# A change to a kernel

A Trainium2 kernel in raw Bass. Each change is traced through the code before it is run; then its result is given, and at the end why.

## The inputs

From the reference program:

~~~python
D_MODEL = 1024
BATCH = 1
SEQ = 2048
DEPTH = 1
CHUNK = 64
N_META = 16
HEAD_DIM = 64
A_HEADS = 8
A_KV_HEADS = 2
A_WINDOW = 128
A_WINDOW_CHUNKS = A_WINDOW // CHUNK
B_HEADS = 8
B_KV_RANK = 128
IDX_HEADS = 8
IDX_DIM = 64
TOPK_MAX = 256
B_Q_BLOCK = 64
D_FF = -(-8 * D_MODEL // (3 * 256)) * 256
DEEPNORM_ALPHA = (2 * DEPTH) ** 0.25
DEEPNORM_BETA = (8 * DEPTH) ** -0.25
A_Q = A_HEADS * HEAD_DIM
A_KV = A_KV_HEADS * HEAD_DIM
B_Q = B_HEADS * HEAD_DIM
IN_COLS = (A_Q, A_KV, A_KV, B_Q, B_KV_RANK, IDX_HEADS * IDX_DIM, IDX_DIM, IDX_HEADS, 2 * D_MODEL)
IN_WIDTH = sum(IN_COLS)
kernel_name = "hybrid_swa_sink_dsa_gated_deepnorm"
_drawn_inputs = setup_inputs
def setup_inputs(seed: int = 0) -> dict:
    key = jax.random.key(seed)
    ks = jax.random.split(key, 24)
    def nrm(k, shape, scale):
        return jax.random.normal(k, shape, jnp.float32) * scale
    beta = DEEPNORM_BETA
    return {
        "x": nrm(ks[0], (BATCH, SEQ, D_MODEL), 1.0),
        "meta_tokens": nrm(ks[1], (N_META, D_MODEL), 1.0),
        "ln0_g": 1.0 + nrm(ks[2], (D_MODEL,), 0.02),
        "ln0_b": nrm(ks[3], (D_MODEL,), 0.02),
        "w_in": nrm(ks[4], (DEPTH, D_MODEL, IN_WIDTH), D_MODEL ** -0.5),
        "b_gate": nrm(ks[5], (DEPTH, 2 * D_MODEL), 0.02),
        "kv_norm_g": 1.0 + nrm(ks[6], (DEPTH, B_KV_RANK), 0.02),
        "w_uk": nrm(ks[7], (DEPTH, B_HEADS, B_KV_RANK, HEAD_DIM), B_KV_RANK ** -0.5),
        "w_uv": nrm(ks[8], (DEPTH, B_HEADS, B_KV_RANK, HEAD_DIM), B_KV_RANK ** -0.5),
        "k_idx_g": 1.0 + nrm(ks[9], (DEPTH, IDX_DIM), 0.02),
        "k_idx_b": nrm(ks[10], (DEPTH, IDX_DIM), 0.02),
        "sinks": nrm(ks[11], (DEPTH, A_HEADS), 0.5),
        "w_o_a": nrm(ks[12], (DEPTH, A_Q, D_MODEL), A_Q ** -0.5 * beta),
        "w_o_b": nrm(ks[13], (DEPTH, B_Q, D_MODEL), B_Q ** -0.5 * beta),
        "w_out": nrm(ks[14], (DEPTH, D_MODEL, D_MODEL), D_MODEL ** -0.5 * beta),
        "ln1_g": 1.0 + nrm(ks[15], (DEPTH, D_MODEL), 0.02),
        "ln1_b": nrm(ks[16], (DEPTH, D_MODEL), 0.02),
        "w_ff_gate": nrm(ks[17], (DEPTH, D_MODEL, D_FF), D_MODEL ** -0.5),
        "w_ff_up": nrm(ks[18], (DEPTH, D_MODEL, D_FF), D_MODEL ** -0.5),
        "w_ff_down": nrm(ks[19], (DEPTH, D_FF, D_MODEL), D_FF ** -0.5 * beta),
        "ln2_g": 1.0 + nrm(ks[20], (DEPTH, D_MODEL), 0.02),
        "ln2_b": nrm(ks[21], (DEPTH, D_MODEL), 0.02),
    }
def setup_inputs(seed=0):
    import zlib
    import numpy as np
    out = dict(_drawn_inputs(seed))
    spreads = {}
    factors = {'meta_tokens': 8.0,
     'b_gate': 8.0,
     'kv_norm_g': 8.0,
     'k_idx_g': 5.134,
     'k_idx_b': 6.364,
     'sinks': 8.0,
     'ln1_g': 2.748,
     'ln1_b': 2.729,
     'ln2_g': 2.953,
     'ln2_b': 2.749}
    for name, (base, spread) in spreads.items():
        noise = np.random.default_rng([zlib.crc32(name.encode()), seed]).standard_normal(out[name].shape)
        drawn = base * np.exp(spread * noise) if base else spread * noise
        out[name] = __import__('jax').numpy.asarray(drawn.astype(out[name].dtype))
    for name, factor in factors.items():
        out[name] = (out[name] * factor).astype(out[name].dtype)
    return out
~~~

## The kernel

This version passes the check below. Parts that the changes do not touch are left out, as marked.

~~~python
from contextlib import ExitStack
import concourse.bass as bass
from concourse import mybir
ALU = mybir.AluOpType
ACT = mybir.ActivationFunctionType
AX = mybir.AxisListType.X
F32 = mybir.dt.float32
F32R = mybir.dt.float32r
I32 = mybir.dt.int32
BF16 = mybir.dt.bfloat16
P = 128
D = 1024
# ... lines 13 to 23 left out
NG = SEQ // GROUP
TPG = GROUP // P
# ... lines 26 to 125 left out
def project_and_select(nc, x, meta_tokens, ln0_g, ln0_b, w_in, b_gate, kv_norm_g, k_idx_g, k_idx_b, h0, proj, v_nat, h_kept, c_kept, dist_kept, late_score, w_uk, wuk_t):
    c_nat_kept, c_hi_kept, c_lo_kept = c_kept
    with Scope(nc, "pj") as s:
# ... lines 129 to 370 left out
        with Scope(nc, "se") as a:
# ... lines 372 to 436 left out
            with nc.Block() as block:
# ... lines 438 to 657 left out
                def _(pe):
# ... lines 659 to 674 left out
                    def piece(u, c):
# ... lines 676 to 712 left out
                    for n in range(FIRST_STEP, LAST_STEP + 1):
# ... lines 714 to 717 left out
                        for u, c in pieces[:len(pieces) // 2]:
                            piece(u, c)
# ... lines 720 to 723 left out
                        for u, c in pieces[len(pieces) // 2:]:
                            piece(u, c)
# ... lines 726 to 1758 left out
def mix_and_ffn(nc, proj, attn, h0, h1_turned_d, h1_nat, comb, f_kept, down_comb, w_o_a, w_o_b, w_out, ln1_g, ln1_b, w_gate, w_up, w_down,
                ln2_g, ln2_b, out, outer):
    with Scope(nc, "ff") as s:
# ... lines 1762 to 1878 left out
        with nc.Block() as block:
            @block.sync
            def _(sp):
# ... lines 1882 to 1919 left out
                        sp.dma_start(dst[:, 2 * u:2 * u + 2, :], src).then_inc(job_loaded[i % 2], 16)
                def store_job(i):
                    kind, p, k = JOBS[i]
                    src = job_m[i % 2] if i < TPG else job_f
                    to = comb[p] if kind == "h" else down_comb
                    sp.wait_ge(job_done, i + 1 + START)
                    sp.dma_start(to[:, :, k, :].rearrange("t p c -> p t c"), src).then_inc(job_stored[i % 2], 16)
                def load_h(piece):
                    p, q, e = piece // (2 * NQ), piece // 2 % NQ, piece % 2
                    if piece >= 2:
                        sp.wait_ge(h_lo_ready, piece - 1 + START)
                    if piece == 0:
                        sp.wait_ge(nat_stored, 16 * (NG - 1) + START)
                        sp.wait_ge(h1_stored, (NG - 1) * 32 * TPG + START)
                        jobs_stored(TPG)
                    if piece == 2 * NQ:
                        jobs_stored(LATE_JOBS)
                    sp.dma_start(hstage[e], h_source(p, q, e)).then_inc(h_loaded[e], 16)
                def load_raw(j):
                    it, m = divmod(j, 2)
                    if j >= 3:
                        sp.wait_ge(f_lo_ready, f_step((j - 3) // 2, NQ - 1, (j - 3) % 2) + 1 + START)
                    elif j < 2:
                        jobs_stored(TPG)
                    else:
                        for u in range(2):
                            sp.wait_ge(lo_ready[u], KT * NG + START)
                    c = it % NI * 2 * P
                    sp.dma_start(raw_f[j % 3], (w_up if m else w_gate).rearrange("(k p) c -> p k c", p=P)[:, :, c:c + 2 * P]).then_inc(raw_loaded[j % 3], 16)
                def store_feature(it, at, c):
                    sp.wait_ge(feat_ready, 4 * it + at + 1 + START)
                    p, k = divmod(it, NI)
                    sp.dma_start(f_kept[p, DOWN.index(("A11", "A22", "A12")[c])][:, k, :], quadrant(it, c)).then_inc(feat_stored[c], 16)
                def store_sum(it, j):
                    sp.wait_ge(fsum_ready, 4 * it + j + 1 + START)
                    p, k = divmod(it, NI)
                    sp.dma_start(f_kept[p, DOWN.index(FSUMS[j])][:, k, :], fsums[:, j, :]).then_inc(fsum_stored[j], 16)
                def load_product(n):
                    if n >= SLOTS:
                        sp.wait_ge(a_lo_ready, (n - SLOTS + 1) * NI + START)
                    sp.dma_start(f_q[n % SLOTS][:, :, :], f_kept[n // NQ, n % NQ]).then_inc(fq_loaded[n % SLOTS], 16)
                def features_kept(its):
                    for c in range(3):
                        sp.wait_ge(feat_stored[c], 16 * its + START)
                    for j in range(4):
                        sp.wait_ge(fsum_stored[j], 16 * its + START)
                def load_b(d):
                    p, q, k = of_step(d)
                    if d >= RING:
                        sp.wait_ge(b_lo_ready, d - RING + 1 + START)
                    else:
                        sp.wait_ge(f_lo_ready, f_step(NPASS * NI - 2, NQ - 1, 1) + 1 + START)
                    if d == 0:
                        jobs_stored(len(JOBS))
                    sp.dma_start(b_raw[:, d % RING, :], b_source(q, k)).then_inc(b_loaded[d % RING], 16)
                def load_resid(p, h):
                    sp.dma_start(resid[h].rearrange("p a d -> p (a d)"), h1_nat[2 * p + h]).then_inc(resid_loaded[h], 16)
                load_w_o(0, 0)
                load_w_o(0, 1)
                load_gates(0, 0)
                load_gates(0, 1)
                for n, v in enumerate((ln1_g, ln1_b)):
                    sp.dma_start(ln[n][:, :], v.to_broadcast([P, D])).then_inc(ln_loaded, 16)
                for g in range(NG):
                    for n in range(2 if g == 0 else 0, KT):
                        if g == NG - 1 and n == 4:
                            store_job(TPG - 1)
                        load_w_o(g, n)
                        if n % 2:
                            load_gates(g, n - 1)
                            load_gates(g, n)
                    for c in range(KT):
                        load_w_out(g, c)
                        if g == 2 and c % 2:
                            load_job(c // 2)
                            if c >= 3:
                                store_job(c // 2 - 1)
                        if g == NG - 1 and c == 1:
                            load_raw(0)
                            load_raw(1)
# ... lines 2000 to 2008 stand in the diff
                    if it == 0 and r in (0, 2, 4, 6):
                        load_h(6 + r)
                        load_h(7 + r)
                    if r in (8, 9, 10, 11) and it:
                        store_sum(it - 1, r - 8)
                    if r == 6:
                        store_feature(it, 0, 0)
                    if r == 13:
                        store_feature(it, 1, 2)
                        store_feature(it, 2, 1)
                    if (p, i) in job_of:
                        if r == 3:
                            load_job(JOBS.index(job_of[p, i]))
                        if r == 11:
                            store_job(JOBS.index(job_of[p, i]))
                    if i == NI - 1 and p + 1 < NPASS and r in (1, 3, 5, 7, 9, 11):
                        load_h(2 * NQ * (p + 1) + r - 1)
                        load_h(2 * NQ * (p + 1) + r)
                    if i == 0 and p and r == 0:
                        load_h(2 * NQ * p + 12)
                        load_h(2 * NQ * p + 13)
                    if r == 10 and 2 * it + 3 < 2 * NPASS * NI:
                        load_raw(2 * it + 3)
                    if r == 11 and 2 * it + 4 < 2 * NPASS * NI:
                        load_raw(2 * it + 4)
                    if it == NPASS * NI - 1:
                        if r in (5, 7, 12, 13):
                            n = (5, 7, 12, 13).index(r)
                            if n == 0:
                                features_kept(NI)
                            sp.wait_ge(product_ready, f_step(it, (1, 2, 4, 5)[n], 1) + 1 + START)
                            load_product(n)
                        if r == 8:
                            for d in range(RING):
                                load_b(d)
                sp.wait_ge(product_ready, F_STEPS + START)
                load_product(SLOTS - 1)
                for d in range(D_STEPS):
                    p, q, k = of_step(d)
                    n = NQ * p + q
                    if d + RING < D_STEPS:
                        load_b(d + RING)
                    if d in (1, 2):
                        store_sum(NPASS * NI - 1, 2 * d - 2)
                        store_sum(NPASS * NI - 1, 2 * d - 1)
                    if d == 3:
                        features_kept(NPASS * NI)
                        sp.wait_ge(nat_stored, 16 * NG + START)
                        load_resid(0, 0)
                        load_resid(0, 1)
                    if k == 4 and SLOTS <= n + 4 < NPASS * NQ:
                        load_product(n + 4)
                    if p == 1 and q == 0 and k == 4:
                        sp.wait_ge(out_stored[0], 16 * TPG + START)
                        load_resid(1, 0)
                    if p == 1 and q == 2 and k == 0:
                        sp.wait_ge(out_stored[1], 16 * TPG + START)
                        load_resid(1, 1)
                for h in range(2):
                    sp.wait_ge(out_stored[h], 16 * TPG * NPASS + START)
            @block.gpsimd
            def _(pool):
                pool.memset(half[:, :], -0.5)
                make_identity(nc, pool, ident, const_ready)
                pool.drain()
                def low_part(u, use):
                    pool.wait_ge(hi_ready[u], use + 1 + START)
                    pool.tensor_tensor(w_lo[u], raw[u], f32(w_hi[u]), ALU.subtract).then_inc(lo_ready[u], 1)
                def low_mix(g, n):
                    pool.wait_ge(mix_hi_ready, KT * g + n + 1 + START)
                    pool.tensor_tensor(mix_lo[:, n, :], mixed[n % 2], f32(mix_hi[:, n, :]), ALU.subtract).then_inc(mix_lo_ready, 1)
                def inverse_root(stage, a):
                    pool.wait_ge(var_ready, TPG * stage + a + 1 + START)
                    pool.tensor_tensor(rstd[:, a:a + 1], var_eps[:, a:a + 1], half[:, :], ALU.pow).then_inc(rstd_ready, 1)
                def combine(i):
                    t = job_m[i % 2] if i < TPG else job_f
                    b11, b21, b12, b22 = [t[:, c, :] for c in range(4)]
                    pool.wait_ge(job_loaded[i % 2], 32 * (i // 2 + 1) + START)
                    pool.tensor_tensor(b11, b12, b11, ALU.subtract)
                    pool.drain()
# ... lines 2089 to 2139 left out
            def _(act):
# ... lines 2141 to 2178 left out
                def store_h1(g):
                    act.wait_ge(h1_ready, TPG * (g + 1) + START)
                    act.dma_start(h1_nat[g], resid[g % 2].rearrange("p a d -> p (a d)")).then_inc(nat_stored, 16)
                def high_h(piece):
                    p, q, e = piece // (2 * NQ), piece // 2 % NQ, piece % 2
                    act.wait_ge(h_loaded[e], 16 * (piece // 2 + 1) + START)
                    if p:
                        act.wait_ge(product_ready, f_step(NI * p - 1, q, 1) + 1 + START)
                    elif q < 3:
                        act.wait_ge(att_lo_ready, KT * NG + START)
                        act.wait_ge(w_used[1], use1(NG - 1, KT - 1) + 1 + START)
                    elif q < 6:
                        act.wait_ge(w_used[1], use1(NG - 1, 2 * KT - 1) + 1 + START)
                    else:
                        act.wait_ge(mix_lo_ready, KT * NG + START)
                        act.wait_ge(h1_stored, (NG - 1) * 32 * TPG + START)
                    act.activation(hop[q][0][:, 2 * e:2 * e + 2, :], hstage[e], ACT.Copy).then_inc(h_hi_ready, 1)
                def high_weight(step):
                    it, q, m = split_step(step)
                    if q in (0, 1, 5):
                        j = 2 * it + m
                        act.wait_ge(raw_loaded[j % 3], 16 * (j // 3 + 1) + START)
                    else:
                        act.wait_ge(sum_ready[m], 4 * it + {"S1": 1, "S3": 2, "S2": 3, "S4": 4}[PRODUCTS[q]] + START)
                    if step >= RING:
                        act.wait_ge(product_ready, step - RING + 1 + START)
                    act.activation(ring[:, step % RING, 0, :].rearrange("p (k c) -> p k c", c=P), f_operand(it, q, m), ACT.Copy).then_inc(f_hi_ready, 1)
                def snapshot(step):
                    it, q, m = split_step(step)
                    act.wait_ge(product_ready, step + 1 + START)
                    if it:
                        act.wait_ge(feat_ready, (4 * it - 1 if q == 0 else 4 * it if q == 2 else 4 * it + 1) + START)
                    elif q == 4:
                        act.wait_ge(feat_ready, 1 + START)
                    act.activation(snap[:, 2 * m + (q == 2), :], bank[:, Z + m, :], ACT.Copy).then_inc(snapped, 1)
                def silu(it, nth, c):
                    if c == 0:
                        if it == 1:
                            act.wait_ge(nat_stored, 16 * NG + START)
                        elif it:
                            act.wait_ge(feat_stored[c], 16 * (it - 1) + START)
                            act.wait_ge(fsum_ready, 4 * (it - 1) + START)
                    elif it:
                        if c < 3:
                            act.wait_ge(feat_stored[c], 16 * it + START)
                        act.wait_ge(fsum_ready, 4 * it + START)
                    elif c == 3:
                        act.wait_ge(h1_stored, 32 * TPG * NG + START)
                    if nth == 2:
                        act.wait_ge(product_ready, f_step(it, 5, 0) + 1 + START)
                        src = bank[:, Z, :]
                    else:
                        act.wait_ge(corner_ready, 6 * it + {0: 1, 1: 3, 3: 5}[nth] + START)
                        src = snap[:, int(nth == 3), :]
                    act.activation(quadrant(it, c), src, ACT.Silu).then_inc(silu_ready, 1)
                def high_a(d):
                    p, q, k = of_step(d)
                    n = NQ * p + q
                    act.wait_ge(fq_loaded[n % SLOTS], 16 * (n // SLOTS + 1) + START)
                    if d < RING:
                        act.wait_ge(f_lo_ready, F_STEPS + START)
                    else:
                        act.wait_ge(d_used, d - RING + 1 + START)
                    act.activation(a_ring[:, d % RING, 0, :], d_operand(n, k), ACT.Copy).then_inc(a_hi_ready, 1)
                def high_b(d):
                    act.wait_ge(b_loaded[d % RING], 16 * (d // RING + 1) + START)
                    if d < RING:
                        act.wait_ge(product_ready, F_STEPS - RING + d + 1 + START)
                    else:
                        act.wait_ge(d_used, d - RING + 1 + START)
                    act.activation(ring[:, d % RING, 0, :], b_raw[:, d % RING, :], ACT.Copy).then_inc(b_hi_ready, 1)
                def store_out(p, h, a):
                    act.wait_ge(h2_ready, TPG * (2 * p + h) + a + 1 + START)
                    row = (2 * p + h) * GROUP + a * P
                    act.dma_start(out[0, row:row + P, :], resid[h][:, a, :]).then_inc(out_stored[h], 16)
                load_att(0)
                high_part(0, use1(0, 0), loaded1(0, 0))
                for k in range(KT):
                    high_att(0, k)
                    if k == 1:
                        high_part(1, use1(0, 1), loaded1(0, 1))
                load_h0(0)
                for g in range(NG):
                    for n in range(KT):
                        high_block(g, n + 2)
                        a = turned_behind(g, n)
                        if a is not None:
                            turned_h1(g - 1, a)
# ... lines 2267 to 2287 stand in the diff
                    if step and step <= F_STEPS and split_step(step - 1)[1] in (0, 2, 4):
                        snapshot(step - 1)
                    if it == 0 and r in (1, 3, 5, 7):
                        high_h(5 + r)
                        high_h(6 + r)
                    if r == 0 and it:
                        silu(it - 1, 3, 3)
                    if r == 4 and step < F_STEPS:
                        silu(it, 0, 0)
                    if r == 11:
                        silu(it, 2, 2)
                        silu(it, 1, 1)
                    if LEAD + 1 <= step + LEAD < F_STEPS and step + LEAD >= RING:
                        high_weight(step + LEAD)
                    if it == 0 and r - 1 in LAST_TURNS:
                        turned_h1(NG - 1, LAST_TURNS[r - 1])
                    if it == 0 and r == 12:
                        store_h1(NG - 1)
                        for n, v in enumerate((ln2_g, ln2_b)):
                            act.dma_start(ln[n][:, :], v.to_broadcast([P, D])).then_inc(ln_loaded, 16)
                    if i == NI - 1 and p + 1 < NPASS and r >= 3 and r % 2:
                        high_h(2 * NQ * (p + 1) + r - 3)
                        high_h(2 * NQ * (p + 1) + r - 2)
                    if p and i == 0 and p < NPASS and r == 1:
                        high_h(2 * NQ * p + 12)
                        high_h(2 * NQ * p + 13)
                    if F_STEPS - LEAD <= step < F_STEPS:
                        high_b(step - F_STEPS + LEAD)
                        high_a(step - F_STEPS + LEAD)
                for d in range(D_STEPS):
                    p, q, k = of_step(d)
                    if d + LEAD < D_STEPS:
                        high_b(d + LEAD)
                        high_a(d + LEAD)
                    if q == NQ - 1 and k - 2 in NORM_AT:
                        store_out(p, 0, NORM_AT.index(k - 2))
                    if p and q == 0 and k - 2 in NORM_AT:
                        store_out(p - 1, 1, NORM_AT.index(k - 2))
                for a in range(TPG):
                    store_out(NPASS - 1, 1, a)
            @block.vector
            def _(dve):
                def low_att(g, k):
                    dve.wait_ge(att_hi_ready, KT * g + k + 1 + START)
                    dve.tensor_tensor(att_lo[:, k, :], att[:, k, :], f32(att_hi[:, k, :]), ALU.subtract).then_inc(att_lo_ready, 1)
                def mix(g, n):
                    u = n % 2
                    pair, i = pair_at["mix", g, n]
                    dve.wait_ge(gates_loaded[u], 32 * (4 * g + n // 2 + 1) + START)
                    dve.wait_ge(w_used[u], use1(g, n) + 1 + START)
                    dve.tensor_tensor(part_a, bank[:, 2 * pair, :], gates[u][:, 0, :], ALU.mult)
                    dve.tensor_tensor(part_b, bank[:, 2 * pair + 1, :], gates[u][:, 1, :], ALU.mult)
                    dve.drain()
                    dve.sem_inc(gates_used[u], 1)
                    dve.sem_inc(pair_free[pair], 1)
                    if KT * g + n >= 2:
                        dve.wait_ge(mix_lo_ready, KT * g + n - 1 + START)
                    dve.tensor_tensor(mixed[u], part_a, part_b, ALU.add).then_inc(mix_ready, 1)
                    dve.drain()
                def add1(g):
                    dve.wait_ge(h0_loaded, 16 * (g + 1) + START)
                    for a in range(TPG):
                        dve.wait_ge(sums_ready, TPG * g + a + 1 + START)
                        for b in range(2):
                            part = resid[g % 2][:, a, b * GROUP:b * GROUP + GROUP]
                            last = dve.scalar_tensor_tensor(out=part, in0=part, scalar=ALPHA, in1=bank[:, 2 * a + b, :], op0=ALU.mult, op1=ALU.add)
                        last.then_inc(pair_free[a], 1)
                        dve.drain()
                def normalize(stage, tile, a, done):
                    for b in range(2):
                        dve.bn_stats(stats[:, a, b, :], tile[:, a, b * 512:b * 512 + 512])
                    dve.drain()
                    dve.bn_aggr(mean_var[:, a, :], stats[:, a, :, :])
                    dve.drain()
                    dve.tensor_scalar(var_eps[:, a:a + 1], mean_var[:, a, 1:2], 1e-5, None, ALU.add).then_inc(var_ready, 1)
                    dve.scalar_tensor_tensor(out=tile[:, a, :], in0=tile[:, a, :], scalar=mean_var[:, a, 0:1], in1=ln[0][:, :],
                                             op0=ALU.subtract, op1=ALU.mult)
                    dve.drain()
                    dve.wait_ge(rstd_ready, TPG * stage + a + 1 + START)
                    dve.scalar_tensor_tensor(out=tile[:, a, :], in0=tile[:, a, :], scalar=rstd[:, a:a + 1], in1=ln[1][:, :],
                                             op0=ALU.mult, op1=ALU.add).then_inc(done, 1)
                    dve.drain()
                def low_h(piece):
                    q, e = piece // 2 % NQ, piece % 2
                    dve.wait_ge(h_hi_ready, piece + 1 + START)
                    dve.tensor_tensor(hop[q][1][:, 2 * e:2 * e + 2, :], hstage[e], f32(hop[q][0][:, 2 * e:2 * e + 2, :]), ALU.subtract).then_inc(h_lo_ready, 1)
                def weight_sums(it, m):
                    j = 2 * it + m
                    b = raw_f[j % 3]
                    a11, a21, a22 = b[:, 0:4, 0:P], b[:, 0:4, P:2 * P], b[:, 4:8, P:2 * P]
                    s1 = sum1[:, m, :].rearrange("p (k c) -> p k c", c=P)
                    dve.wait_ge(raw_loaded[j % 3], 16 * (j // 3 + 1) + START)
                    if it:
                        dve.wait_ge(f_lo_ready, f_step(it - 1, 3, m) + 1 + START)
                    dve.tensor_tensor(s1, a21, a22, ALU.add).then_inc(sum_ready[m], 1)
                    dve.drain()
                    dve.tensor_tensor(a21, a11, a21, ALU.subtract).then_inc(sum_ready[m], 1)
                    dve.wait_ge(f_lo_ready, f_step(it, 0, m) + 1 + START)
                    dve.drain()
                    dve.tensor_tensor(a11, s1, a11, ALU.subtract).then_inc(sum_ready[m], 1)
                    dve.drain()
                def last_sum(it, m):
                    b = raw_f[(2 * it + m) % 3]
                    dve.wait_ge(f_lo_ready, f_step(it, 1, m) + 1 + START)
                    dve.tensor_tensor(b[:, 4:8, 0:P], b[:, 4:8, 0:P], b[:, 0:4, 0:P], ALU.subtract).then_inc(sum_ready[m], 1)
                    dve.drain()
                def corner(it, which, m):
                    q, at = {"11": (1, 0), "22": (3, 0), "12": (6, 1)}[which]
                    dve.wait_ge(product_ready, f_step(it, q, m) + 1 + START)
                    dve.wait_ge(snapped, 6 * it + {"11": 1, "22": 5, "12": 3}[which] + m + START)
                    tile = snap[:, 2 * m + at, :]
                    dve.tensor_tensor(tile, bank[:, (X if which == "11" else W) + m, :], tile, ALU.add).then_inc(corner_ready, 1)
                def feature(it, nth, c):
                    dve.drain()
                    dve.wait_ge(silu_ready, 4 * it + {0: 1, 1: 3, 2: 2, 3: 4}[nth] + START)
                    if nth == 2:
                        dve.wait_ge(product_ready, f_step(it, 5, 1) + 1 + START)
                        up = bank[:, Z + 1, :]
                    else:
                        up = snap[:, 2 + int(nth == 3), :]
                    dve.tensor_tensor(quadrant(it, c), quadrant(it, c), up, ALU.mult).then_inc(feat_ready, 1)
                def low_a(d):
                    p, q, k = of_step(d)
                    dve.wait_ge(a_hi_ready, d + 1 + START)
                    dve.tensor_tensor(a_ring[:, d % RING, 1, :], d_operand(NQ * p + q, k), f32(a_ring[:, d % RING, 0, :]), ALU.subtract).then_inc(a_lo_ready, 1)
                def feature_sum(it, j):
                    a11, a22, a12, a21 = [quadrant(it, c) for c in range(4)]
                    s1, s3, s2, s4 = [fsums[:, c, :] for c in range(4)]
                    out_to, x, y, op = ((s1, a21, a22, ALU.add), (s3, a11, a21, ALU.subtract), (s2, s1, a11, ALU.subtract), (s4, a12, s2, ALU.subtract))[j]
                    if it:
                        dve.wait_ge(fsum_stored[j], 16 * it + START)
                    elif j == 0:
                        dve.wait_ge(nat_stored, 16 * NG + START)
                    dve.drain()
                    dve.tensor_tensor(out_to, x, y, op).then_inc(fsum_ready, 1)
                def gather(p, q, a):
                    n = NQ * p + q
                    if a < TPG - 1:
                        dve.wait_ge(d_sums, (TPG - 1) * n + a + 1 + START)
                    else:
                        dve.wait_ge(d_used, NI * (n + 1) + START)
                    h, b, first = {0: (0, 0, True), 1: (0, 0, False), 2: (0, 1, True), 3: (1, 1, True), 4: (1, 1, False), 5: (0, 1, False), 6: (1, 0, True)}[q]
                    if first:
                        dve.wait_ge(resid_loaded[h], 16 * (p + 1) + START)
                    part = resid[h][:, a, b * GROUP:b * GROUP + GROUP]
                    src = bank[:, (0 if q in (0, 2, 4, 6) else TPG) + a, :]
                    dve.drain()
                    if first:
                        dve.scalar_tensor_tensor(out=part, in0=part, scalar=ALPHA, in1=src, op0=ALU.mult, op1=ALU.add).then_inc(added, 1)
                    else:
                        dve.tensor_tensor(part, src, part, ALU.add).then_inc(added, 1)
                for k in range(KT):
                    low_att(0, k)
                for n in range(KT):
                    mix(0, n)
                dve.wait_ge(ln_loaded, 32 + START)
                for g in range(NG - 1):
                    for k in range(KT):
                        low_att(g + 1, k)
                    add1(g)
                    for a in range(TPG):
                        normalize(g, resid[g % 2], a, h1_ready)
                        mix(g + 1, a)
                    for n in range(TPG, KT):
                        mix(g + 1, n)
                low_h(0)
                low_h(1)
                weight_sums(0, 0)
                weight_sums(0, 1)
                for piece in range(2, 6):
                    low_h(piece)
                add1(NG - 1)
                for step in range(F_STEPS + 2):
                    it, r = divmod(step, PER_IT)
                    p, i = divmod(it, NI)
                    real = step < F_STEPS
                    if r == 0 and it:
                        corner(it - 1, "12", 1)
                        if real:
                            weight_sums(it, 1)
                    if it == 0 and r in (2, 4, 6, 8):
                        low_h(4 + r)
                        low_h(5 + r)
                        normalize(NG - 1, resid[(NG - 1) % 2], r // 2 - 1, h1_ready)
                    if r == 1 and it:
                        feature(it - 1, 3, 3)
                    if real and r == 2:
                        last_sum(it, 0)
                    if real and r == 3:
                        corner(it, "11", 0)
                        last_sum(it, 1)
                    if r == 4:
                        corner(it, "11", 1)
                    if r == 5:
                        feature(it, 0, 0)
                    if real and it and r in (6, 7, 8, 9):
                        feature_sum(it - 1, r - 6)
                    if r == 10:
                        corner(it, "22", 0)
                    if r == 11:
                        corner(it, "22", 1)
                    if r == 12:
                        feature(it, 2, 2)
                        feature(it, 1, 1)
                    if r == 13:
                        corner(it, "12", 0)
                        if it + 1 < NPASS * NI:
                            weight_sums(it + 1, 0)
                    if i == NI - 1 and p + 1 < NPASS and r >= 4 and r % 2 == 0:
                        low_h(2 * NQ * (p + 1) + r - 4)
                        low_h(2 * NQ * (p + 1) + r - 3)
                    if p and i == 0 and p < NPASS and r in (0, 2):
                        low_h(2 * NQ * p + 10 + r)
                        low_h(2 * NQ * p + 11 + r)
                    if step == F_STEPS - 1:
                        for d in range(LEAD):
                            low_a(d)
                dve.wait_ge(ln_loaded, 64 + START)
                for d in range(D_STEPS):
                    p, q, k = of_step(d)
                    n = NQ * p + q
                    for a in range(TPG):
                        if n and k == (a if q else 0):
                            gather(*divmod(n - 1, NQ), a)
                    if d + LEAD < D_STEPS:
                        low_a(d + LEAD)
                    if d in (0, 1):
                        feature_sum(NPASS * NI - 1, 2 * d)
                        feature_sum(NPASS * NI - 1, 2 * d + 1)
                    if k in NORM_AT:
                        dve.drain()
                    if q == NQ - 1 and k in NORM_AT:
                        normalize(NG + 2 * p, resid[0], NORM_AT.index(k), h2_ready)
                    if p and q == 0 and k in NORM_AT:
                        normalize(NG + 2 * p - 1, resid[1], NORM_AT.index(k), h2_ready)
                for a in range(TPG):
                    gather(NPASS - 1, NQ - 1, a)
                dve.drain()
                for a in range(TPG):
                    normalize(NG + 2 * NPASS - 1, resid[1], a, h2_ready)
            @block.tensor
            def _(pe):
                def weights(u, use):
                    pe.wait_ge(hi_ready[u], use + 1 + START)
                    pe.wait_ge(lo_ready[u], use + 1 + START)
                def turned(dst, u, first, count, hi, lo, hi_first, waits=None):
                    for c in range(count):
                        if waits is not None:
                            pe.wait_ge(att_lo_ready, waits + c + 1 + START)
                        w = slice((first + c) * P, (first + c) * P + P)
                        last = matmul3(pe, dst, w_hi[u][:, w], w_lo[u][:, w], hi[:, hi_first + c, :], lo[:, hi_first + c, :],
                                       c == 0, c == count - 1)
                    return last
                def mix(g, n):
# ... lines 2542 to 2681 left out
~~~

## The check

Each version is built for the chip and then run in the instruction-level simulator with its race detector on. The run must end, and the outputs must be finite and agree with the reference within bounds. A version can fail by a data race, a semaphore race, a deadlock, NaN or inf, wrong values, a read of memory that it has not written, or a refusal by the build. The simulator fills memory that was never written with NaN and refuses most reads of bytes that still belong to an earlier tile. The race detector takes semaphore waits and drains, with what follows from them, as order. Queue order serves between TensorE's matmuls and transposes, except in the row-tile case below; on another engine it does not order a compute instruction's write after an earlier compute instruction's read, whatever the distance. It also counts as data races, when nothing orders them, two engines on one PSUM bank and 32-partition quadrant, reads included; two matmuls from different row tiles of one tiling mode into one bank and quadrant; and two Pool instructions in which different Q7 cores both read or both write the same 16 partitions, the cores being counted from each operand's start partition. A wait on an engine's compute instruction covers its earlier compute instructions. Most reads of SBUF or PSUM bytes last written under another tensor's name are refused, padding included.

## Change 1, to the kernel above

~~~diff
--- before.py
+++ after.py
@@ -2000,9 +2000,9 @@
                         if g == NG - 1 and c == 3:
                             load_h(0)
                             load_h(1)
-                load_raw(2)
                 for piece in range(2, 6):
                     load_h(piece)
+                load_raw(2)
                 for step in range(F_STEPS):
                     it, r = divmod(step, PER_IT)
                     p, i = divmod(it, NI)
@@ -2267,21 +2267,22 @@
                         high_mix(g, n)
                         if n == 2 and g + 1 < NG:
                             load_att(g + 1)
+                        if n == TPG + 1 and g:
+                            store_h1(g - 1)
                     for c in range(KT):
                         if g + 1 < NG:
                             high_att(g + 1, c)
                         high_block(g, KT + c + 2)
-                        if c == 0 and g:
-                            store_h1(g - 1)
                         if c == KT - 1 and g + 1 < NG:
                             load_h0(g + 1)
+                        if g == NG - 1 and c in (1, 2):
+                            high_h(c - 1)
                         if g == NG - 1 and c in (4, 5):
-                            high_h(c - 4)
+                            high_h(2 * c - 6)
+                            high_h(2 * c - 5)
                         if g == NG - 1 and c >= 6:
                             high_weight(2 * c - 12)
                             high_weight(2 * c - 11)
-                for piece in range(2, 6):
-                    high_h(piece)
                 for step in range(F_STEPS + 2):
                     it, r = divmod(step, PER_IT)
                     p, i = divmod(it, NI)
~~~

### Trace

1. Hunks in order.
 - SP: `load_raw(2)` moves behind `load_h(2..5)`. It touches raw_f[2], hstage[0/1], raw_loaded[2] and h_loaded.
 - ACT, n loop: `store_h1(g - 1)` moves from c == 0 to n == TPG + 1 = 5. It touches resid, h1_nat and nat_stored.
 - ACT, c loop at g = 3: `high_h(0)` and `high_h(1)` move from c = 4, 5 to c = 1, 2.
 - ACT: `high_h(2..5)` move from behind the c loop into c = 4 (pieces 2, 3) and c = 5 (pieces 4, 5). They touch hop[1], hop[2], hstage and h_hi_ready.
 - `high_weight(0..3)` keep their place at c = 6, 7.

2. Sizes: SEQ 2048 with groups of 512 columns gives NG = 4 and TPG = 4. D = 1024 gives KT = 8. D_FF = 2816 in pieces of 256 gives NI = 11. All waits carry the same START, which is dropped below.

3. Does `store_h1` at n = 5 wait for work that needs a later ACT instruction? It waits `h1_ready` >= 4g. DVE runs `normalize(g - 1, ..., a, h1_ready)` and then `mix(g, a)` for a = 0..3, so the fourth increment needs only mix(g, 0..2) before it. `high_mix(g, n)` for n = 5 stands ahead of the store, and mix(g, 5) comes after all four normalizes on DVE. The wait on h1_ready also orders the DMA read after the resid writes. Closed.

4. Can `high_h(0)` at c = 1 finish? It needs h_loaded[0] >= 16. SP issues load_h(0) after `load_w_out(3, 3)`, which is block 11. ACT issues `high_block(3, 11)` just before high_h(0). load_h(0) waits nat_stored >= 48, and store_h1(2) is already issued at n = 5 of g = 3. It also waits h1_stored >= 384 and jobs_stored(4). The turned_behind table and the definition of jobs_stored are left out, so that part is not decided here. The overwrite of hop[0] is held by att_lo_ready >= 32 and by w_used[1] past use1(3, 7). No failure is shown.

5. Pieces 2 and 3 at c = 4. load_h(2) waits `h_lo_ready` >= 1 and load_h(3) waits >= 2. Those are DVE low_h(0) and low_h(1), which need h_hi_ready >= 1 and 2, supplied at c = 1 and 2. DVE reaches them after mix(3, 7), whose blocks ACT has already handled. high_h(2) and high_h(3) therefore need nothing later on ACT. They complete.

6. Pieces 4 and 5 at c = 5. high_h(4) waits `h_loaded[e], 16 * (piece // 2 + 1)` = h_loaded[0] >= 48, the third load into hstage[0]. That load is load_h(4), which waits `h_lo_ready, piece - 1` = 3. The third increment is low_h(2).

7. Where does DVE issue low_h(2)? Its order is low_h(0), low_h(1), weight_sums(0, 0), weight_sums(0, 1), then `for piece in range(2, 6): low_h(piece)`. weight_sums(0, 0) issues two tensor_tensor instructions and then `dve.wait_ge(f_lo_ready, f_step(it, 0, m) + 1 + START)`, unconditionally, for the low part of weight step 0. weight_sums(0, 1) does the same for its step.

8. Who allows f_lo_ready to rise? The low part of step 0 is the operand minus its rounded copy in ring[:, 0, 0, :]. That copy is written only by `high_weight(0)`, which increments f_hi_ready. The producer of f_lo_ready is in left-out Pool lines; the printed DVE code never increments it. The rounded copy must exist before its remainder. The only printed call that makes step 0 is `high_weight(2 * c - 12)` at c = 6, behind high_h(4) and high_h(5) on the same ACT queue. The Trainium skill's page on PSUM states that the ScalarE queue is strict FIFO, so c = 6 cannot overtake c = 5.

9. Cycle: ACT high_h(4) waits for SP load_h(4). load_h(4) waits for DVE low_h(2). low_h(2) stands behind weight_sums(0, 0), which waits for f_lo_ready of step 0. That needs ACT high_weight(0), which stands behind high_h(4). Before the change, high_weight(0..3) preceded high_h(2..5), and this chain was open.

10. Could an earlier count satisfy high_h(4)? At the stall, hstage[0] has received pieces 0 and 2 only, so h_loaded[0] stands at 32. h_lo_ready stands at 2. Neither value reaches its threshold, and START shifts both sides equally.

11. Moved `load_raw(2)`: SP now blocks in load_h(4) before it. raw_f[2] is first used for it = 1, so it is not a link in the cycle. weight_sums(0, m) needs raw 0 and 1, issued earlier at c = 1. This move neither causes nor cures the stall.

12. Ranking: the moved h1 store and the early pieces 0 to 3 show no printed fault. The four-link cycle from step 9 depends on no timing and is met on every schedule in group 3, before the feed-forward weights are rounded. The forecast is a run that stops with ACT, SP, DVE and then the consumers waiting for ever.

Verdict before the run: it deadlocks (chance of passing: 3 in 100).

### Result

The version deadlocked.

~~~text
DeadlockException: Deadlock detected!
simulate(): machine quiescent with 17 timeline(s) still parked — deadlock:
  core 0 I-24295: parked on SemWait { wait: SyncWait { sync_type: semaphore, id: 168, ant_name: Some("ff_h_lo_ready"), wait_mode: sem_ge_imm, wait_value: Some(4), wait_reg: None }, receive_overhead_ns: 0 }
  core 0 I-25484: parked on SemWait { wait: SyncWait { sync_type: semaphore, id: 162, ant_name: Some("ff_f_hi_ready"), wait_mode: sem_ge_imm, wait_value: Some(2), wait_reg: None }, receive_overhead_ns: 35 }
  core 0 I-27080: parked on SemWait { wait: SyncWait { sync_type: semaphore, id: 171, ant_name: Some("ff_h_loaded0"), wait_mode: sem_ge_imm, wait_value: Some(49), wait_reg: None }, receive_overhead_ns: 4 }
[cut]
~~~

## Trying a fix

Step 9 found this fault. With START at 1, ff_h_loaded0 >= 49 is high_h(4), ff_h_lo_ready >= 4 is load_h(4), and ff_f_hi_ready >= 2 is likely Pool's low part of weight step 0. Pieces 4 and 5 must follow high_weight(0) and high_weight(1).

~~~diff
--- before.py
+++ after.py
@@ -2278,10 +2278,12 @@
                         if g == NG - 1 and c in (1, 2):
                             high_h(c - 1)
-                        if g == NG - 1 and c in (4, 5):
-                            high_h(2 * c - 6)
-                            high_h(2 * c - 5)
+                        if g == NG - 1 and c == 4:
+                            high_h(2)
+                            high_h(3)
                         if g == NG - 1 and c >= 6:
                             high_weight(2 * c - 12)
                             high_weight(2 * c - 11)
+                for piece in range(4, 6):
+                    high_h(piece)
                 for step in range(F_STEPS + 2):
                     it, r = divmod(step, PER_IT)
~~~

ACT now issues high_weight(0..3) before high_h(4), so both weight_sums calls can finish, low_h(2) and low_h(3) follow, and load_h(4) and load_h(5) start. Piece order and all counts stay. The stall at 49 shows that pieces 0 to 3 were already passed. What remains is a race that the deadlock hid: high_h(0..3) now come before later blocks, and left-out aliases of hop rest on the printed waits. Those waits cover att and block 7, so a pass is expected. Chance of passing: 87 in 100.

The patched version passed the check.

The run confirms in the simulator that the cycle is gone; the version was not run on a chip. "What remains is a race that the deadlock hid" named a risk, not a fault: the check found no race. The patch cures the fault and gives up only the early place of pieces 4 and 5. "Pieces 4 and 5 must follow high_weight(0) and high_weight(1)" is too strong: the DVE order, with both `weight_sums` calls ahead of `low_h(2)` and `low_h(3)`, is another place to mend the cycle. The Pool reading guessed at left-out lines.

## Why change 1 failed

The rule comes from the code: no queue may hold, behind a wait, the increment on which that wait depends through other queues. Before the change, `high_weight(0)` to `high_weight(3)` stood ahead of `high_h(2..5)`, so `weight_sums` could finish first. The Trainium skill's page on PSUM calls the ScalarE queue strict FIFO, and these waits would hang a chip too; not run there.

The trace in hindsight. The forecast was right. Step 9 decided it by joining the queues, resting on steps 6 to 8, and step 10's counts fit the reported waits. Step 8 inferred the producer of `f_lo_ready` from left-out Pool lines; the reported wait on `ff_f_hi_ready` supports it. Step 4 left `jobs_stored` and `turned_behind` open; the first run got past `load_h(0)` to `load_h(4)`, so neither stalled it. The patched version passed with pieces 0 to 3 still early, so the check found no second fault.

To carry over. When an instruction that waits is moved ahead of other work on its queue, follow its wait back through the other queues, and check that the increment it needs does not stand there behind a wait for that other work. A double-buffered load, round, subtract chain is one such case.
